# A change to a kernel

A Trainium2 kernel in Tile for eight cores. Each change is traced through the code before it is run; then its result is given, and at the end why.

## The inputs

From the reference program:

~~~python
D_MODEL = 2048
BATCH = 1
SEQ = 512
DEPTH = 1
GRID_W = 64
HEAD_DIM = 128
MIX_WIDTH = D_MODEL
NA_WIDTH = MIX_WIDTH // 2
DA_WIDTH = MIX_WIDTH - NA_WIDTH
NA_HEADS = NA_WIDTH // HEAD_DIM
DA_HEADS = DA_WIDTH // HEAD_DIM
DA_QK_DIM = HEAD_DIM // 2
NA_WIN_ROWS_MAX = 8
NA_WIN_COLS = 16
T5_BUCKETS = 32
T5_MAX_DIST = 128
D_FF = -(-8 * D_MODEL // (3 * 256)) * 256
Q_BLOCK = 128
EPS = 1e-6
PROJ_WIDTH = 3 * NA_WIDTH + 2 * DA_HEADS * 2 * DA_QK_DIM + DA_WIDTH
kernel_name = "hybrid_na_diffattn_adaln_block"
_drawn_inputs = setup_float32
def setup_float32(seed: int = 0) -> dict:
    key = jax.random.key(0)
    ks = jax.random.split(key, 20)
    f32 = jnp.float32
    D = D_MODEL
    nrm = lambda k, shape, s: jax.random.normal(k, shape, f32) * s
    return {
        "x": nrm(ks[0], (BATCH, SEQ, D), 1.0),
        "c": nrm(ks[1], (BATCH, D), 1.0),
        "w_ada": nrm(ks[2], (DEPTH, D, 6 * D), 0.5 * D ** -0.5),
        "b_ada": nrm(ks[3], (DEPTH, 6 * D), 0.01),
        "norm1_g": 1.0 + nrm(ks[4], (DEPTH, D), 0.02),
        "w_in": nrm(ks[5], (DEPTH, D, PROJ_WIDTH), D ** -0.5),
        "na_rpb": nrm(ks[6], (DEPTH, NA_HEADS, 2 * NA_WIN_ROWS_MAX - 1, 2 * NA_WIN_COLS - 1), 0.5),
        "na_out_g": 1.0 + nrm(ks[7], (DEPTH, NA_WIDTH), 0.02),
        "da_lambda": nrm(ks[8], (DEPTH, 4, DA_QK_DIM), 0.1),
        "da_subln_g": 1.0 + nrm(ks[9], (DEPTH, HEAD_DIM), 0.02),
        "t5_table": nrm(ks[10], (T5_BUCKETS, DA_HEADS), 0.5),
        "w_out": nrm(ks[11], (DEPTH, MIX_WIDTH, D), MIX_WIDTH ** -0.5),
        "norm2_g": 1.0 + nrm(ks[12], (DEPTH, D), 0.02),
        "w_gate": nrm(ks[13], (DEPTH, D, D_FF), D ** -0.5),
        "w_up": nrm(ks[14], (DEPTH, D, D_FF), D ** -0.5),
        "w_down": nrm(ks[15], (DEPTH, D_FF, D), D_FF ** -0.5),
        "final_g": 1.0 + nrm(ks[16], (D,), 0.02),
    }
def setup_float32(seed=0):
    import zlib
    import numpy as np
    out = dict(_drawn_inputs(seed))
    spreads = {}
    factors = {'b_ada': 3.978,
     'norm1_g': 8.0,
     'na_out_g': 8.0,
     'da_lambda': 5.745,
     'da_subln_g': 8.0,
     't5_table': 2.825,
     'norm2_g': 8.0,
     'final_g': 2.906}
    for name, (base, spread) in spreads.items():
        noise = np.random.default_rng([zlib.crc32(name.encode()), seed]).standard_normal(out[name].shape)
        drawn = base * np.exp(spread * noise) if base else spread * noise
        out[name] = __import__('jax').numpy.asarray(drawn.astype(out[name].dtype))
    for name, factor in factors.items():
        out[name] = (out[name] * factor).astype(out[name].dtype)
    return out
def setup_inputs():
    return {k: jnp.asarray(v).astype(jnp.bfloat16) for k, v in setup_float32(0).items()}
~~~

## The kernel

This version passes the check below. Parts that the changes do not touch are left out, as marked.

~~~python
import concourse.bass as bass
from concourse import mybir
BF = mybir.dt.bfloat16
HF = mybir.dt.float16
F32 = mybir.dt.float32
AF = mybir.ActivationFunctionType
OP = mybir.AluOpType
AX = mybir.AxisListType
EPS = 1e-6
NEG = -1.0e30
ALL = ("core_a", "core_b", "hbm")
T5_STARTS = [(-511, 15), (-90, 14), (-63, 13), (-45, 12), (-31, 11), (-22, 10), (-15, 9), (-11, 8),
# ... lines 13 to 15 left out
def input_shard_spec():
    return {
# ... lines 18 to 24 left out
        "w_down": (None, None, ALL),
        "final_g": (ALL,),
    }
def kernel(tc, ins, outs):
    nc = tc.nc
    V, S, G, T, Y = nc.vector, nc.scalar, nc.gpsimd, nc.tensor, nc.sync
    cores = [list(range(8))]
# ... lines 32 to 37 stand in the diff
    queue = []
    def load(dst, src, depth=4, after=None):
        i = Y.dma_start(out=dst, in_=src)
        if len(queue) >= depth:
            dep(i, queue[-depth])
        if after is not None:
# ... lines 44 to 50 stand in the diff
          PEo):
        NB = {"pj": 3, "sc": 2, "tr": 2, "mi": 1}
        def bank(shape, dt, name, tag="mi"):
            return ps.tile(shape, dt, name=name, tag=tag, bufs=NB[tag])
        MA = sb.tile([128, 8, 2], F32, name="MA")
        MB = sb.tile([128, 8, 2], F32, name="MB")
        M2 = sb.tile([128, 8, 4], F32, name="M2")
        ODA = sb.tile([128, 8, 512], BF, name="ODA", tag="r6", bufs=2)
        ONA = sb.tile([128, 8, 512], BF, name="ONA", tag="r6", bufs=2)
# ... lines 60 to 67 stand in the diff
            o = apos[0]
# ... lines 69 to 77 stand in the diff
                n = dst.shape[1]
                e = nhalf[:] if n == 1 else nhalf[:].to_broadcast([128, n])
                G.tensor_tensor(out=dst, in0=src, in1=e, op=OP.pow)
            def rsqrt_eps(dst, src, scale=1.0):
                V.tensor_scalar(out=dst, in0=src, scalar1=scale, scalar2=EPS, op0=OP.mult, op1=OP.add)
                pw(dst, dst)
            def gather(cc, k, dst, src, pat="R p f -> S p R f"):
                inc = cc.remote_dma_broadcast_einops(dst, src, remote_sem=cc.sems[k], repeat=pat)
                cc.wait_inc(cc.sems[k], inc, acquire=[dst])
# ... lines 87 to 92 stand in the diff
            brow2 = sb.tile([4, 256], BF, name="brow2")
            ad1 = [sb.tile([128, 16, 256], BF, name=f"ad1{s}", tag="r4", bufs=2) for s in range(2)]
            winv = ins["w_in"][0].rearrange("(k p) f -> p k f", p=128)
            SEG = [3072, 4096, 5120, 0, 1024, 2048]
            wi = sb.tile([128, 16, 6, 128], BF, name="wi", tag="r1", bufs=1)
            def load_wi(k0, k1, segs):
                for s in segs:
                    load(wi[:, k0:k1, s, :], winv[:, k0:k1, bass.ds(pid * 128 + SEG[s], 128)])
# ... lines 101 to 130 stand in the diff
            G.affine_select(out=ident[:], in_=onesb[:], pattern=[[-1, 128]], compare_op=OP.is_equal, fill=0.0,
                            base=0, channel_multiplier=1)
            id16 = sb.tile([128, 128], HF, name="id16")
            V.tensor_copy(out=id16[:], in_=ident[:])
            flip = sb.tile([128, 128], BF, name="flip")
            G.affine_select(out=flip[:], in_=onesb[:], pattern=[[1, 128]], compare_op=OP.is_equal, fill=0.0,
                            base=-127, channel_multiplier=1)
            onef = sb.tile([128, 1], F32, name="onef")
            V.memset(onef[:], 1.0)
            def spread(nm, parts, scale, n):
                sums = sb.tile([128, n], F32, name="su" + nm)
                V.tensor_reduce(out=sums[:], in_=parts, axis=AX.X, op=OP.add)
                rsqrt_eps(sums[:], sums[:], scale=scale)
                dia = sb.tile([128, n, 128], F32, name="di" + nm, tag="dia", bufs=1)
                pb_ = bank([128, n, 128], F32, "pb" + nm, "tr")
                for i in range(n):
                    V.tensor_scalar(out=dia[:, i], in0=ident[:], scalar1=sums[:, i:i + 1], scalar2=None, op0=OP.mult)
                    T.matmul(pb_[:, i], lhsT=onef[:].to_broadcast([128, 128]), rhs=dia[:, i], start=True, stop=True)
                return pb_[:].rearrange("p a b -> p (a b)")
# ... lines 150 to 158 left out
            V.tensor_scalar(out=ec[:], in0=ec[:], scalar1=1.0, scalar2=None, op0=OP.add)
            V.reciprocal(out=ec[:], in_=ec[:])
            cs = sb.tile([128, 16], HF, name="cs")
            V.tensor_tensor(out=cs[:], in0=pc[:, 0:16], in1=ec[:], op=OP.mult)
            gn1 = sb.tile([128, 16], F32, name="gn1")
            V.tensor_copy(out=gn1[:], in_=pc[:, 16:32])
            def gemv(dst, w, c0, br, bs, bh):
# ... lines 166 to 171 stand in the diff
                pm = bank([128, 2], F32, f"pm{s}")
                for h in range(2):
                    gemv(pm[:, h:h + 1], ad1[s], 128 * h, brow, s, h)
# ... lines 175 to 184 stand in the diff
                    if k % 3 == 1:
                        S.activation(xT[:, kt], xT[:, kt], AF.Identity, scale=a1[:, kt:kt + 1], bias=sh)
                    else:
                        V.tensor_scalar(out=xT[:, kt], in0=xT[:, kt], scalar1=a1[:, kt:kt + 1], scalar2=sh,
                                        op0=OP.mult, op1=OP.add)
            mod1(0)
# ... lines 191 to 256 stand in the diff
            V.tensor_reduce(out=lr[:], in_=lm[:], axis=AX.X, op=OP.add)
            le = sb.tile([128, 2], F32, name="le")
            S.activation(le[:], lr[:], AF.Exp)
            nlam = sb.tile([128, 1], F32, name="nlam")
            V.scalar_tensor_tensor(out=nlam[:], in0=le[:, 1:2], scalar=0.2, in1=le[:, 0:1], op0=OP.subtract, op1=OP.subtract)
            pqd, pkd = bank([128, 512], F32, "pqd", "pj"), bank([128, 512], F32, "pkd", "pj")
            pvd = bank([128, 4, 128], F32, "pvd", "pj")
# ... lines 264 to 282 left out
            gcol = sb.tile([128, 4], F32, name="gcol")
# ... lines 284 to 289 left out
            od = sb.tile([128, 512], BF, name="od")
# ... lines 291 to 293 left out
            def da_scores(qt):
                for m in range(2):
                    s_ = bank([128, 512], F32, f"sd{qt}{m}", "sc")
                    T.matmul(s_[:], lhsT=qd[64 * m:64 * m + 64, 128 * qt:128 * qt + 128], rhs=kd[64 * m:64 * m + 64, :],
                             start=True, stop=False)
                    T.matmul(s_[:], lhsT=flip[:], rhs=W5[:, 384 - 128 * qt:896 - 128 * qt], start=False, stop=True)
                    V.tensor_reduce(out=nmx[:, qt, m:m + 1], in_=s_[:], axis=AX.X, op=OP.max, negate=True)
                    S.activation(pbuf[m][qt % 2], s_[:], AF.Exp, bias=nmx[:, qt, m:m + 1], accum_out=sm[:, qt, m:m + 1])
            def da_mix(qt):
# ... lines 303 to 307 left out
                pt = bank([128, 4, 128], F32, f"ptd{qt}", "tr")
                first = None
                for k in range(4):
                    for m in range(2):
                        a = T.matmul(pt[:, k], lhsT=pbuf[m][qt % 2][:, 128 * k:128 * k + 128], rhs=d[:, m],
# ... lines 313 to 315 left out
                        elif m == 0:
                            dep(a, first, False)
                V.tensor_copy(out=aT[:, :, 128 * qt:128 * qt + 128], in_=pt[:])
# ... lines 319 to 336 stand in the diff
            kn_ = [0]
            def nk(n):
                for k in range(kn_[0], kn_[0] + n):
                    for p, s in ((pqn, 3), (pkn, 4), (pvn, 5)):
                        T.matmul(p[:], lhsT=wi[:, k, s], rhs=hT[:, k], start=(k == 0), stop=(k == 15))
# ... lines 342 to 365 stand in the diff
            vnT = at(512)
            S.activation(qn.rearrange("p (h r c) -> p h r c", h=8, r=8), pqn[:].rearrange("p (r h c) -> p h r c", r=8, h=8),
                         AF.Copy, scale=128.0 ** -0.5)
            V.tensor_copy(out=kn.rearrange("p (h r c) -> p h r c", h=8, r=8),
                          in_=pkn[:].rearrange("p (r h c) -> p h r c", r=8, h=8))
            S.copy(out=vnT.rearrange("p (h r c) -> p h r c", h=8, r=8), in_=pvn[:].rearrange("p (r h c) -> p h r c", r=8, h=8))
            nmn = sb.tile([128, 4], F32, name="nmn")
# ... lines 373 to 399 stand in the diff
            def na_scores(j):
                w = 128 if j == 0 else 256
                s_ = bank([128, 256], F32, f"sn{j}", "sc")
                if j == 0:
                    T.matmul(s_[0:64, 0:128], lhsT=qn[:, 0:64], rhs=kn[:, 0:128], start=True, stop=False)
                    T.matmul(s_[64:128, 0:128], lhsT=qn[:, 448:512], rhs=kn[:, 384:512], start=True, stop=False)
                    T.matmul(s_[0:64, 0:128], lhsT=flip[:, 0:64], rhs=BA, start=False, stop=True)
                    T.matmul(s_[64:128, 0:128], lhsT=flip[:, 64:128], rhs=BA, start=False, stop=True)
                else:
                    T.matmul(s_[:], lhsT=qn[:, 128 * j - 64:128 * j + 64], rhs=kn[:, 128 * j - 128:128 * j + 128],
                             start=True, stop=False)
# ... lines 411 to 432 stand in the diff
            xTo = sb.tile([128, 2, 512], BF, name="xTo")
            def mod2(i):
                a, j, bs = ((0, 0, 2), (0, 1, 4), (1, 0, 3))[i]
                for h in range(2):
                    gemv(pm2[:, 2 * i + h:2 * i + h + 1], ad2[a], 256 * j + 128 * h, brow2, bs - 2, h)
            def mod2_done():
# ... lines 439 to 445 stand in the diff
                    T.transpose(pt[:, t], xo[:, t, 128 * j:128 * j + 128], ident[:])
                V.tensor_copy(out=xTo[:, j], in_=pt[:].rearrange("p a b -> p (a b)"))
            base = sb.tile([128, 2, 512], F32, name="base", tag="k4")
            def da_base(th, j):
                pd = bank([128, 256], F32, f"pmd{th}{j}", "pj")
                for R in range(8):
                    T.matmul(pd[:], lhsT=wo[:, 8 + R, 128 * j:128 * j + 128], rhs=ODA[:, R, 256 * th:256 * th + 256],
# ... lines 453 to 501 stand in the diff
                pd = bank([128, 256], F32, f"pmn{th}{j}", "pj")
                for R in range(8):
                    T.matmul(pd[:], lhsT=wo[:, R, 128 * j:128 * j + 128], rhs=ONA[:, R, 256 * th:256 * th + 256],
                             start=(R == 0), stop=(R == 7))
                t_ = sb.tile([128, 256], F32, name=f"tm{th}{j}", tag="f1", bufs=3)
                V.scalar_tensor_tensor(out=t_[:], in0=pd[:], scalar=g1c[:, j:j + 1], in1=rn[:, 256 * th:256 * th + 256],
                                       op0=OP.mult, op1=OP.mult)
                V.tensor_tensor(out=x2p[:, th, j], in0=t_[:], in1=base[:, j, 256 * th:256 * th + 256], op=OP.add)
# ... lines 510 to 512 left out
            def x2_sums(th):
                psx = bank([128, 2], F32, f"psx{th}", "tr")
                colsum(psx, [sqx[th][:, 0], sqx[th][:, 1]], 2)
                sxc = sb.tile([128, 2], F32, name=f"sxc{th}")
                V.tensor_copy(out=sxc[:], in_=psx[:])
                gather(c1, 10 + th, S2R[:, th], sxc[:])
# ... lines 519 to 556 stand in the diff
                for k in range(16):
                    t_ = sb.tile([128, 256], BF, name=f"ht{th}{k}", tag="ht", bufs=3)
                    V.tensor_tensor(out=t_[:], in0=X2R[:, th, k // 2, k % 2], in1=r2[:], op=OP.mult)
                    if k % 2 == 0:
                        S.activation(h2[:, k, 256 * th:256 * th + 256], t_[:], AF.Identity,
                                     scale=M2[:, k // 2, k % 2:k % 2 + 1], bias=M2[:, k // 2, 2 + k % 2:3 + k % 2])
                    else:
                        V.tensor_scalar(out=h2[:, k, 256 * th:256 * th + 256], in0=t_[:],
# ... lines 565 to 571 stand in the diff
                    b = T.matmul(pt[:, 1], lhsT=w[:, 704 + 128 * i:832 + 128 * i], rhs=r, start=False, stop=(k == 15),
                                 skip_group_check=True)
                    if k == 0:
                        dep(b, a, False)
                else:
                    T.matmul(pt[:, 0], lhsT=gu5[:, k], rhs=r,
                             start=(k == 0), stop=(k == 15))
            def finish_ff(cc, k, pt, th, i):
                n = 128 if i < 5 else 64
                s_ = sb.tile([128, 256], BF, name=f"sl{th}{i}", tag="sl", bufs=2)
# ... lines 582 to 586 left out
                else:
# ... lines 588 to 590 left out
                    d0, d1 = FFb[th][0:64, 9:17], FFb[th][64:128, 8:16]
                    inc = cc.remote_dma_broadcast_einops(d0, f_[0:64], remote_sem=cc.sems[k], repeat="R p f -> S p R f")
                    inc += cc.remote_dma_broadcast_einops(d1, f_[0:64], remote_sem=cc.sems[k], repeat="R p f -> S p R f")
                    cc.wait_inc(cc.sems[k], inc, acquire=[d0, d1])
            make_h2(0)
            pts = [bank([128, 2, 256], F32, f"gu0{i}", ("pj", "pj", "pj", "sc")[i]) for i in range(4)]
# ... lines 597 to 619 stand in the diff
            for t in range(4):
                th, o = t // 2, 128 * (t % 2)
                pd = bank([128, 256], F32, f"pdn{t}", "pj")
                n = 0
                for i in range(5):
                    for R in range(8):
# ... lines 626 to 645 left out
~~~

## The check

Each version is built for the chip and then run in the instruction-level simulator with its race detector on. The run must end, and the outputs must be finite and agree with the reference within bounds. A version can fail by a data race, a semaphore race, a deadlock, NaN or inf, wrong values, a read of memory that it has not written, or a refusal by the build. The simulator fills memory that was never written with NaN and refuses most reads of bytes that still belong to an earlier tile. Tile gives a tile its slot at its first write; tiles of one tag take their slots in the order in which the code first writes them, while other ready work may be reordered; a deadlock over slots is found when the kernel is built. The race detector takes semaphore waits and drains, with what follows from them, as order. Queue order serves between TensorE's matmuls and transposes, except in the row-tile case below; on another engine it does not order a compute instruction's write after an earlier compute instruction's read, whatever the distance. It also counts as data races, when nothing orders them, two engines on one PSUM bank and 32-partition quadrant, reads included; two matmuls from different row tiles of one tiling mode into one bank and quadrant; and two Pool instructions in which different Q7 cores both read or both write the same 16 partitions, the cores being counted from each operand's start partition. A wait on an engine's compute instruction covers its earlier compute instructions. Most reads of SBUF or PSUM bytes last written under another tensor's name are refused, padding included.

## Change 1, to the kernel above

~~~diff
--- before.py
+++ after.py
@@ -32,6 +32,8 @@
     pid = Y.partition_id()
     out = outs[0][0]
     def dep(a, b, sync=True):
+        if not sync:
+            return
         tc.add_manual_dep(a.ins, b.ins.name, mybir.DependencyInfo(
             mybir.DependencyClass.Sync if sync else mybir.DependencyClass.NoSync,
             mybir.DependencyReason.DATA), reason="order")
@@ -44,7 +46,7 @@
             dep(i, after)
         queue.append(i)
         return i
-    PEo = tc.manual_schedule(engines={mybir.EngineType.PE})
+    PEo = tc.manual_schedule()
     with (tc.sbuf_pool(name="sb", bufs=1) as sb,
           tc.psum_pool(name="ps", bufs=1) as ps,
           tc.tile_pool(name="dr", bufs=1, space=bass.MemoryType.DRAM) as dr,
@@ -60,8 +62,6 @@
         SNA = sb.tile([128, 8, 4], F32, name="SNA")
         X2R = sb.tile([128, 2, 8, 2, 256], BF, name="X2R", tag="r7", bufs=1)
         S2R = sb.tile([128, 2, 8, 2], F32, name="S2R")
-        FFa = [sb.tile([128, 4, 8, 256], BF, name="FFa0")]
-        FFb = [sb.tile([128, 17, 256], BF, name="FFb0")]
         arena = sb.tile([128, 12736], BF, name="arena", tag="r5", bufs=1)
         apos = [0]
         def at(n, dt=HF):
@@ -69,9 +69,8 @@
             apos[0] += n
             assert apos[0] <= 12736
             return arena[:, o:o + n].bitcast(dt)
-        with tc.collective(replica_groups=cores, sems=18, stream="one",
-                           shared_outs=[MA[:], MB[:], M2[:], ODA[:], ONA[:], SNA[:], X2R[:], S2R[:],
-                                        FFa[0][:], FFb[0][:]]) as c1:
+        with tc.collective(replica_groups=cores, sems=12, stream="one",
+                           shared_outs=[MA[:], MB[:], M2[:], ODA[:], ONA[:], SNA[:], X2R[:], S2R[:]]) as c1:
             nhalf = sb.tile([128, 1], F32, name="nhalf")
             V.memset(nhalf[:], -0.5)
             def pw(dst, src):
@@ -87,6 +86,10 @@
             cg = sb.tile([32, 128], BF, name="cg")
             S.dma_start(out=cg[0:16, :], in_=ins["c"][0].rearrange("(k p) -> k p", p=128))
             S.dma_start(out=cg[16:32, :], in_=ins["norm1_g"][0].rearrange("(k p) -> k p", p=128))
+            trow = sb.tile([1, 32], BF, name="trow")
+            S.dma_start(out=trow[:], in_=ins["t5_table"][:, :].rearrange("a b -> b a"))
+            rp = sb.tile([15, 31], BF, name="rp")
+            S.dma_start(out=rp[:], in_=ins["na_rpb"][0, 0])
             wav = ins["w_ada"][0].rearrange("(k p) f -> p k f", p=128)
             poff = pid * 256 + (pid // 4) * 1024
             brow = sb.tile([2, 256], BF, name="brow")
@@ -101,30 +104,48 @@
             def load_ad1(s):
                 for h in range(2):
                     load(ad1[s][:, 8 * h:8 * h + 8], wav[:, 8 * h:8 * h + 8, bass.ds(poff + 1024 * s, 256)])
+            xa = sb.tile([128, 4, 2048], BF, name="xa", tag="r2", bufs=2)
+            xn = sb.tile([128, 4, 2048], HF, name="xn", tag="r2", bufs=2)
+            xv = ins["x"][0].rearrange("(t p) f -> p t f", p=128)
             load_ad1(0)
             for s in range(2):
                 Y.dma_start(out=brow[s:s + 1, :], in_=ins["b_ada"][:, bass.ds(poff + 1024 * s, 256)])
-            xa = sb.tile([128, 4, 2048], BF, name="xa", tag="r2", bufs=2)
-            xn = sb.tile([128, 4, 2048], HF, name="xn", tag="r2", bufs=2)
-            xv = ins["x"][0].rearrange("(t p) f -> p t f", p=128)
             for t in range(4):
                 load(xa[:, t], xv[:, t])
             load_wi(0, 4, range(3))
             load_ad1(1)
-            trow = sb.tile([1, 32], BF, name="trow")
-            Y.dma_start(out=trow[:], in_=ins["t5_table"][:, :].rearrange("a b -> b a"))
-            rp = sb.tile([15, 31], BF, name="rp")
-            Y.dma_start(out=rp[:], in_=ins["na_rpb"][0, 0])
             load_wi(4, 8, range(3))
             load_wi(8, 12, range(3))
             load_wi(12, 16, range(3))
-            lamt = sb.tile([128, 4, 64], BF, name="lamt")
-            Y.dma_start(out=lamt[:].rearrange("p a b -> p (a b)"),
-                        in_=ins["da_lambda"][:, :, :].rearrange("o a b -> o (a b)").to_broadcast([128, 256]))
-            grow = sb.tile([4, 128], BF, name="grow")
-            Y.dma_start(out=grow[0:2], in_=ins["norm2_g"][0].rearrange("(k p) -> k p", p=128))
-            Y.dma_start(out=grow[2:3], in_=ins["na_out_g"][:, :])
-            Y.dma_start(out=grow[3:4], in_=ins["da_subln_g"][:, :])
+            for hh in range(2):
+                load_wi(8 * hh, 8 * hh + 4, range(3, 6))
+                load_wi(8 * hh + 4, 8 * hh + 8, range(3, 6))
+            for s in range(2, 6):
+                Y.dma_start(out=brow2[s - 2:s - 1, :], in_=ins["b_ada"][:, bass.ds(pid * 256 + 2048 * s, 256)])
+            xo = sb.tile([128, 4, 256], BF, name="xo", tag="xo")
+            load(xo[:], xv[:, :, bass.ds(pid * 256, 256)])
+            ad2 = [sb.tile([128, 16, 512], BF, name="ad2a", tag="ffa"), sb.tile([128, 16, 256], BF, name="ad2b", tag="ffb")]
+            def load_ad2(t, j, s):
+                for h in range(2):
+                    load(t[:, 8 * h:8 * h + 8, 256 * j:256 * j + 256], wav[:, 8 * h:8 * h + 8, bass.ds(pid * 256 + 2048 * s, 256)])
+            load_ad2(ad2[0], 0, 2)
+            load_ad2(ad2[0], 1, 4)
+            load_ad2(ad2[1], 0, 3)
+            wo = sb.tile([128, 16, 256], BF, name="wo", tag="r4", bufs=2)
+            wov = ins["w_out"][0].rearrange("(k p) f -> p k f", p=128)
+            for h in (1, 0):
+                load(wo[:, 8 * h:8 * h + 8], wov[:, 8 * h:8 * h + 8])
+            gu = [sb.tile([128, 5, 1408], BF, name=f"gu{q}", tag="r2", bufs=2) for q in range(2)]
+            gu.append(sb.tile([128, 6, 1408], BF, name="gu2", tag="r1", bufs=1))
+            wgv = ins["w_gate"][0].rearrange("(k p) f -> p k f", p=128)
+            wuv = ins["w_up"][0].rearrange("(k p) f -> p k f", p=128)
+            def load_gu(q, k0, n, depth):
+                k = 5 * q + k0
+                load(gu[q][:, k0:k0 + n, 0:704], wgv[:, k:k + n], depth)
+                load(gu[q][:, k0:k0 + n, 704:1408], wuv[:, k:k + n], depth)
+            for q in range(2):
+                load_gu(q, 0, 2, 4)
+                load_gu(q, 2, 3, 4)
             onesb = sb.tile([128, 128], BF, name="onesb")
             V.memset(onesb[:], 1.0)
             ident = sb.tile([128, 128], BF, name="ident")
@@ -166,6 +187,39 @@
                 for k in range(16):
                     T.matmul(dst, lhsT=w[:, k, c0:c0 + 128], rhs=cs[:, k:k + 1], start=(k == 0), stop=False)
                 T.matmul(dst, lhsT=br[:, 128 * bh:128 * bh + 128], rhs=ident[0:br.shape[0], bs:bs + 1], start=False, stop=True)
+            Fr = sb.tile([1, 1024], BF, name="Fr", tag="row", bufs=1)
+            for (s0, b), (s1, _) in zip(T5_STARTS[:-1], T5_STARTS[1:]):
+                V.tensor_copy(out=Fr[:, s0 + 511:s1 + 511], in_=trow[:, b:b + 1].to_broadcast([1, s1 - s0]))
+            V.memset(Fr[:, 1023:1024], 0.0)
+            PB = sb.tile([15, 48], BF, name="PB")
+            V.memset(PB[:], NEG)
+            V.tensor_copy(out=PB[:, 15:31], in_=rp[:, 7:23])
+            Fd = dr.tile([1, 1024], BF, name="Fd")
+            Pd = dr.tile([15, 48], BF, name="Pd")
+            EB = dr.tile([16, 15, 32], BF, name="EB")
+            EA = dr.tile([2, 8, 15, 16], BF, name="EA")
+            W5 = at(896, BF)
+            tB = at(256, BF).rearrange("p (a b) -> p a b", a=8)
+            tA = at(128, BF).rearrange("p (a b) -> p a b", a=8)
+            BB = at(256, BF)
+            BA = at(128, BF)
+            pda, rda, eb, ea, fda = Pd[:], ins["na_rpb"][0, 0], EB[:], EA[:], Fd[:]
+            def tables(n):
+                if n == 0:
+                    S.dma_start(out=Fd[:], in_=Fr[:])
+                    S.dma_start(out=Pd[:], in_=PB[:])
+                    for h in range(2):
+                        S.dma_start(out=EA[h], in_=bass.AP(rda.tensor, rda.offset + 8 - 8 * h, [[1, 8], [31, 15], [1, 16]]))
+                elif n == 1:
+                    S.dma_start(out=W5, in_=bass.AP(fda.tensor, fda.offset, [[1, 128], [1, 896]]))
+                    S.dma_start(out=EB[:], in_=bass.AP(pda.tensor, pda.offset, [[1, 16], [48, 15], [1, 32]]))
+                    for h in range(2):
+                        S.dma_start(out=tA[64 * h:64 * h + 64].rearrange("p a b -> p (a b)"),
+                                    in_=bass.AP(ea.tensor, ea.offset + (1 - h) * 8 * 240, [[16, 8], [240, 8], [1, 128]]))
+                else:
+                    for h in range(2):
+                        S.dma_start(out=tB[64 * h:64 * h + 64].rearrange("p a b -> p (a b)"),
+                                    in_=bass.AP(eb.tensor, eb.offset + h * 8 * 480, [[32, 8], [480, 8], [1, 256]]))
             a1 = sb.tile([128, 16], F32, name="a1")
             def mod1(s):
                 M = (MA, MB)[s]
@@ -175,10 +229,10 @@
                 mp = sb.tile([128, 2], F32, name=f"mp{s}")
                 V.tensor_copy(out=mp[:], in_=pm[:])
                 gather(c1, s, M[:], mp[:])
+            def modulate(s):
+                M = (MA, MB)[s]
                 V.scalar_tensor_tensor(out=a1[:, 8 * s:8 * s + 8], in0=M[:, 4:8, :].rearrange("p a b -> p (a b)"), scalar=1.0,
                                        in1=gn1[:, 8 * s:8 * s + 8], op0=OP.add, op1=OP.mult)
-            def modulate(s):
-                M = (MA, MB)[s]
                 for k in range(8):
                     kt = 8 * s + k
                     sh = M[:, k // 2, (k % 2):(k % 2) + 1]
@@ -191,66 +245,57 @@
             xT = sb.tile([128, 16, 512], HF, name="xT", tag="r3", bufs=1)
             ms = sb.tile([128, 4, 2], F32, name="ms")
             rx = sb.tile([128, 4], F32, name="rx")
-            for t in range(4):
-                S.activation(xn[:, t, 0:1024], xa[:, t, 0:1024], AF.Square, scale=2048.0 ** -0.5, accum_out=ms[:, t, 0:1])
-                V.tensor_tensor_reduce(out=xn[:, t, 1024:2048], in0=xa[:, t, 1024:2048], in1=xa[:, t, 1024:2048],
+            CA = 1280
+            def x_stat(t):
+                S.activation(xn[:, t, 0:CA], xa[:, t, 0:CA], AF.Square, scale=2048.0 ** -0.5, accum_out=ms[:, t, 0:1])
+                V.tensor_tensor_reduce(out=xn[:, t, CA:2048], in0=xa[:, t, CA:2048], in1=xa[:, t, CA:2048],
                                        scale=1.0 / 2048, scalar=0.0, op0=OP.mult, op1=OP.add, accum_out=ms[:, t, 1:2])
+            def x_rs(t):
                 V.tensor_scalar(out=rx[:, t:t + 1], in0=ms[:, t, 0:1], scalar1=ms[:, t, 1:2], scalar2=EPS, op0=OP.add, op1=OP.add)
                 pw(rx[:, t:t + 1], rx[:, t:t + 1])
+            def x_tr(t):
                 V.tensor_scalar(out=xn[:, t], in0=xa[:, t], scalar1=rx[:, t:t + 1], scalar2=None, op0=OP.mult)
                 for h in range(2):
-                    pt = bank([128, 8, 128], HF, f"pt{t}{h}", "tr")
+                    pt = bank([128, 8, 128], HF, f"pt{t}{h}", ("tr", "sc")[h])
                     for k in range(8):
                         T.transpose(pt[:, k], xn[:, t, (8 * h + k) * 128:(8 * h + k + 1) * 128], id16[:])
-                    if h == 0:
-                        V.tensor_copy(out=xT[:, 8 * h:8 * h + 8, 128 * t:128 * t + 128], in_=pt[:])
-                    else:
-                        S.copy(out=xT[:, 8 * h:8 * h + 8, 128 * t:128 * t + 128], in_=pt[:])
+                    xp.append(pt)
+            def x_ev(t):
+                V.tensor_copy(out=xT[:, 0:8, 128 * t:128 * t + 128], in_=xp[2 * t][:])
+                S.copy(out=xT[:, 8:16, 128 * t:128 * t + 128], in_=xp[2 * t + 1][:])
+            xp = []
+            x_stat(0)
+            x_rs(0)
+            tables(0)
+            x_stat(1)
+            x_tr(0)
+            x_rs(1)
+            x_ev(0)
+            x_stat(2)
+            x_tr(1)
+            x_rs(2)
+            tables(1)
+            x_ev(1)
+            x_stat(3)
+            x_tr(2)
+            x_rs(3)
+            x_ev(2)
+            x_tr(3)
+            x_ev(3)
             modulate(0)
             mod1(1)
+            tables(2)
+            lamt = sb.tile([128, 4, 64], BF, name="lamt")
+            S.dma_start(out=lamt[:].rearrange("p a b -> p (a b)"),
+                        in_=ins["da_lambda"][:, :, :].rearrange("o a b -> o (a b)").to_broadcast([128, 256]))
+            grow = sb.tile([4, 128], BF, name="grow")
+            S.dma_start(out=grow[0:2], in_=ins["norm2_g"][0].rearrange("(k p) -> k p", p=128))
+            S.dma_start(out=grow[2:3], in_=ins["na_out_g"][:, :])
+            S.dma_start(out=grow[3:4], in_=ins["da_subln_g"][:, :])
             modulate(1)
             hT = xT
-            Fr = sb.tile([1, 1024], BF, name="Fr", tag="row", bufs=2)
-            for (s0, b), (s1, _) in zip(T5_STARTS[:-1], T5_STARTS[1:]):
-                G.tensor_copy(out=Fr[:, s0 + 511:s1 + 511], in_=trow[:, b:b + 1].to_broadcast([1, s1 - s0]))
-            G.memset(Fr[:, 1023:1024], 0.0)
-            Fd = dr.tile([1, 1024], BF, name="Fd")
-            Y.dma_start(out=Fd[:], in_=Fr[:])
-            W5 = at(896, BF)
-            fda = Fd[:]
-            Y.dma_start(out=W5, in_=bass.AP(fda.tensor, fda.offset, [[1, 128], [1, 896]]))
-            PB = sb.tile([15, 48], BF, name="PB")
-            G.memset(PB[:], NEG)
-            G.tensor_copy(out=PB[:, 15:31], in_=rp[:, 7:23])
-            Pd = dr.tile([15, 48], BF, name="Pd")
-            Y.dma_start(out=Pd[:], in_=PB[:])
-            Rd = dr.tile([15, 31], BF, name="Rd")
-            Y.dma_start(out=Rd[:], in_=rp[:])
-            tB = at(256, BF).rearrange("p (a b) -> p a b", a=8)
-            tA = at(128, BF).rearrange("p (a b) -> p a b", a=8)
-            pda, rda = Pd[:], Rd[:]
-            EB = dr.tile([16, 15, 32], BF, name="EB")
-            EA = dr.tile([2, 8, 15, 16], BF, name="EA")
-            Y.dma_start(out=EB[:], in_=bass.AP(pda.tensor, pda.offset, [[1, 16], [48, 15], [1, 32]]))
-            for h in range(2):
-                Y.dma_start(out=EA[h], in_=bass.AP(rda.tensor, rda.offset + 8 - 8 * h, [[1, 8], [31, 15], [1, 16]]))
-            eb, ea = EB[:], EA[:]
-            for h in range(2):
-                Y.dma_start(out=tB[64 * h:64 * h + 64].rearrange("p a b -> p (a b)"),
-                            in_=bass.AP(eb.tensor, eb.offset + h * 8 * 480, [[32, 8], [480, 8], [1, 256]]))
-                Y.dma_start(out=tA[64 * h:64 * h + 64].rearrange("p a b -> p (a b)"),
-                            in_=bass.AP(ea.tensor, ea.offset + (1 - h) * 8 * 240, [[16, 8], [240, 8], [1, 128]]))
-            BB = at(256, BF)
             G.tensor_copy(out=BB.rearrange("p (h r c) -> p h r c", r=8, c=8), in_=tB.rearrange("p r (h c) -> p h r c", c=8))
-            BA = at(128, BF)
             G.tensor_copy(out=BA.rearrange("p (h r c) -> p h r c", r=8, c=8), in_=tA.rearrange("p r (h c) -> p h r c", c=8))
-            for hh in range(2):
-                load_wi(8 * hh, 8 * hh + 4, range(3, 6))
-                load_wi(8 * hh + 4, 8 * hh + 8, range(3, 6))
-            for s in range(2, 6):
-                Y.dma_start(out=brow2[s - 2:s - 1, :], in_=ins["b_ada"][:, bass.ds(pid * 256 + 2048 * s, 256)])
-            xo = sb.tile([128, 4, 256], BF, name="xo", tag="xo")
-            load(xo[:], xv[:, :, bass.ds(pid * 256, 256)])
             lm = sb.tile([128, 2, 64], F32, name="lm", tag="f1", bufs=3)
             lr = sb.tile([128, 2], F32, name="lr")
             V.tensor_tensor(out=lm[:], in0=lamt[:, 0:4:2], in1=lamt[:, 1:4:2], op=OP.mult)
@@ -319,18 +364,19 @@
             obuf = [at(128) for _ in range(2)]
             ssd = sb.tile([128, 4], F32, name="ssd")
             obs = {}
+            pos = {}
             def da_out(qt):
                 po = bank([128, 128], F32, f"po{qt}", "mi")
                 for k in range(4):
                     T.matmul(po[:], lhsT=aT[:, k, 128 * qt:128 * qt + 128], rhs=vd[:, k], start=(k == 0), stop=(k == 3))
+                S.activation(obuf[qt % 2], po[:], AF.Square, scale=128.0 ** -0.5, accum_out=ssd[:, qt:qt + 1])
+                rsqrt_eps(ssd[:, qt:qt + 1], ssd[:, qt:qt + 1])
+                pos[qt] = po
+            def da_fin(qt):
                 ob = obuf[qt % 2]
-                S.activation(ob, po[:], AF.Square, scale=128.0 ** -0.5, accum_out=ssd[:, qt:qt + 1])
-                rsqrt_eps(ssd[:, qt:qt + 1], ssd[:, qt:qt + 1])
-                V.tensor_scalar(out=ob, in0=po[:], scalar1=ssd[:, qt:qt + 1], scalar2=None, op0=OP.mult)
-                obs[qt] = ob
-            def da_fin(qt):
+                V.tensor_scalar(out=ob, in0=pos[qt][:], scalar1=ssd[:, qt:qt + 1], scalar2=None, op0=OP.mult)
                 pt = bank([128, 128], HF, f"pto{qt}", "tr")
-                T.transpose(pt[:], obs[qt], id16[:])
+                T.transpose(pt[:], ob, id16[:])
                 V.tensor_scalar(out=od[:, 128 * qt:128 * qt + 128], in0=pt[:], scalar1=g08[:, 0:1], scalar2=None, op0=OP.mult)
             pqn, pkn = bank([128, 512], F32, "pqn", "pj"), bank([128, 512], F32, "pkn", "pj")
             pvn = bank([128, 512], F32, "pvn", "pj")
@@ -342,24 +388,34 @@
                 kn_[0] += n
             nk(1)
             da_scores(0)
-            nk(3)
+            nk(2)
             da_scores(1)
             nk(2)
             da_mix(0)
             nk(1)
             da_out(0)
-            nk(1)
             da_mix(1)
             nk(1)
+            da_scores(2)
             da_fin(0)
+            nk(1)
             da_out(1)
-            da_scores(2)
-            nk(3)
+            nk(2)
             da_fin(1)
             gather(c1, 3, ODA[:, :, 0:256], od[:, 0:256])
             da_scores(3)
-            nk(4)
+            nk(1)
             da_mix(2)
+            nk(1)
+            da_out(2)
+            nk(1)
+            da_mix(3)
+            da_fin(2)
+            nk(1)
+            da_out(3)
+            nk(2)
+            da_fin(3)
+            gather(c1, 4, ODA[:, :, 256:512], od[:, 256:512])
             qn = at(512)
             kn = at(512)
             vn = at(512).rearrange("p (a b) -> p a b", a=4)
@@ -373,27 +429,19 @@
             smn = sb.tile([128, 4], F32, name="smn")
             rsn = sb.tile([128, 4], F32, name="rsn")
             pon = bank([128, 512], F32, "pon", "pj")
-            ad2 = [sb.tile([128, 16, 512], BF, name=f"ad2{s}", tag="r2", bufs=2) for s in range(2)]
-            def load_ad2(s):
-                i, j = {2: (0, 0), 4: (0, 1), 3: (1, 0), 5: (1, 1)}[s]
-                for h in range(2):
-                    load(ad2[i][:, 8 * h:8 * h + 8, 256 * j:256 * j + 256],
-                         wav[:, 8 * h:8 * h + 8, bass.ds(pid * 256 + 2048 * s, 256)])
-            for s in (2, 4, 3):
-                load_ad2(s)
-            wo = sb.tile([128, 16, 256], BF, name="wo", tag="r4", bufs=2)
-            wov = ins["w_out"][0].rearrange("(k p) f -> p k f", p=128)
-            for h in (1, 0):
-                load(wo[:, 8 * h:8 * h + 8], wov[:, 8 * h:8 * h + 8])
-            load_ad2(5)
-            gu = [sb.tile([128, 8, 1408], BF, name="gu0", tag="r1", bufs=1), sb.tile([128, 8, 1408], BF, name="gu1", tag="r5", bufs=1)]
-            wgv = ins["w_gate"][0].rearrange("(k p) f -> p k f", p=128)
-            wuv = ins["w_up"][0].rearrange("(k p) f -> p k f", p=128)
-            for k in range(0, 16, 2):
-                load(gu[k // 8][:, k % 8:k % 8 + 2, 0:704], wgv[:, k:k + 2])
-                load(gu[k // 8][:, k % 8:k % 8 + 2, 704:1408], wuv[:, k:k + 2])
+            load_gu(2, 0, 2, 3)
+            load_gu(2, 2, 2, 3)
+            load_gu(2, 4, 2, 3)
             gfb = sb.tile([128, 256], BF, name="gfb")
             Y.dma_start(out=gfb[:], in_=ins["final_g"][:].rearrange("(o f) -> o f", o=1).to_broadcast([128, 256]))
+            wd = [sb.tile([128, 11, 256], BF, name=f"wd{q}", tag=("r4" if q < 2 else "r6"), bufs=2) for q in range(4)]
+            wdv = ins["w_down"][0]
+            def load_wd(q):
+                for R in (2 * q, 2 * q + 1):
+                    z = R % 2
+                    load(wd[q][:, 5 * z:5 * z + 5], wdv[704 * R:704 * R + 640].rearrange("(i p) f -> p i f", p=128))
+                    load(wd[q][64 * z:64 * z + 64, 10], wdv[704 * R + 640:704 * R + 704])
+            load_wd(0)
             pnb = [at(256) for _ in range(4)]
             pTn = [at(256).rearrange("p (a b) -> p a b", a=2) for _ in range(4)]
             dgn = [at(128) for _ in range(4)]
@@ -411,22 +459,28 @@
                     T.matmul(s_[:], lhsT=flip[:], rhs=BB, start=False, stop=True)
                 V.tensor_reduce(out=nmn[:, j:j + 1], in_=s_[:, 0:w], axis=AX.X, op=OP.max, negate=True)
                 S.activation(pnb[j][:, 0:w], s_[:, 0:w], AF.Exp, bias=nmn[:, j:j + 1], accum_out=smn[:, j:j + 1])
-            def na_rest(j):
+            def na_mix(j):
                 w = 128 if j == 0 else 256
                 V.reciprocal(out=rsn[:, j:j + 1], in_=smn[:, j:j + 1])
                 V.tensor_scalar(out=dgn[j], in0=id16[:], scalar1=rsn[:, j:j + 1], scalar2=None, op0=OP.mult)
                 pt = bank([128, 2, 128], F32, f"ptn{j}", "tr")
                 for b in range(w // 128):
                     T.matmul(pt[:, b], lhsT=pnb[j][:, 128 * b:128 * b + 128], rhs=dgn[j], start=True, stop=True)
+                V.tensor_copy(out=pTn[j][:, 0:w // 128], in_=pt[:, 0:w // 128])
+            sqn = sb.tile([128, 512], BF, name="sqn", tag="sq", bufs=2)
+            def na_out(j):
                 pT = pTn[j]
-                V.tensor_copy(out=pT[:, 0:w // 128], in_=pt[:, 0:w // 128])
                 if j == 0:
                     T.matmul(pon[:, 0:64], lhsT=vn[:, 0], rhs=pT[:, 0, 0:64], start=True, stop=True)
                     T.matmul(pon[:, 448:512], lhsT=vn[:, 3], rhs=pT[:, 0, 64:128], start=True, stop=True)
+                    sl = [slice(0, 64), slice(448, 512)]
                 else:
                     for b in range(2):
                         T.matmul(pon[:, 128 * j - 64:128 * j + 64], lhsT=vn[:, j - 1 + b], rhs=pT[:, b],
                                  start=(b == 0), stop=(b == 1))
+                    sl = [slice(128 * j - 64, 128 * j + 64)]
+                for z in sl:
+                    S.activation(sqn[:, z], pon[:, z], AF.Square)
             pm2 = bank([128, 6], F32, "pm2", "pj")
             g1c = sb.tile([128, 2], F32, name="g1c")
             m2p = sb.tile([128, 4], F32, name="m2p")
@@ -439,7 +493,6 @@
                 V.tensor_copy(out=g1c[:], in_=pm2[:, 0:2])
                 V.scalar_tensor_tensor(out=m2p[:, 0:2], in0=pm2[:, 2:4], scalar=1.0, in1=gcol[:, 0:2], op0=OP.add, op1=OP.mult)
                 V.tensor_copy(out=m2p[:, 2:4], in_=pm2[:, 4:6])
-                gather(c1, 2, M2[:], m2p[:])
             def xown(j):
                 pt = bank([128, 4, 128], BF, f"pxo{j}", "tr")
                 for t in range(4):
@@ -453,49 +506,50 @@
                              start=(R == 0), stop=(R == 7))
                 V.scalar_tensor_tensor(out=base[:, j, 256 * th:256 * th + 256], in0=pd[:], scalar=g1c[:, j:j + 1],
                                        in1=xTo[:, j, 256 * th:256 * th + 256], op0=OP.mult, op1=OP.add)
-            xown(0)
-            xown(1)
+            mod2(0)
+            na_scores(0)
+            na_scores(1)
             pvt = bank([128, 4, 128], HF, "pvt", "tr")
             for b in range(4):
                 T.transpose(pvt[:, b], vnT[:, 128 * b:128 * b + 128], id16[:])
             S.copy(out=vn, in_=pvt[:])
-            na_scores(0)
-            na_scores(1)
-            mod2(0)
-            da_out(2)
-            na_rest(0)
             na_scores(2)
-            da_mix(3)
-            na_rest(1)
+            na_mix(0)
+            na_mix(1)
             na_scores(3)
             mod2(1)
-            da_fin(2)
-            na_rest(2)
-            da_out(3)
+            na_out(0)
+            na_out(1)
+            na_mix(2)
             mod2(2)
+            na_mix(3)
+            na_out(2)
+            xown(0)
+            na_out(3)
             mod2_done()
-            na_rest(3)
             onp = sb.tile([128, 512], BF, name="onp")
             pn_nat = pon[:].rearrange("p (h r c) -> p r h c", h=8, r=8)
             on_nat = onp[:].rearrange("p (r h c) -> p r h c", r=8, h=8)
-            sqn = sb.tile([128, 512], BF, name="sqn", tag="sq", bufs=2)
-            sq_nat = sqn[:].rearrange("p (r h c) -> p r h c", r=8, h=8)
-            for th in range(2):
-                V.tensor_scalar(out=on_nat[:, 4 * th:4 * th + 4], in0=pn_nat[:, 4 * th:4 * th + 4],
-                                scalar1=gcol[:, 2:3], scalar2=None, op0=OP.mult)
-                gather(c1, 5 + th, ONA[:, :, 256 * th:256 * th + 256], onp[:, 256 * th:256 * th + 256])
-            S.activation(sq_nat, pn_nat, AF.Square)
-            da_fin(3)
-            gather(c1, 4, ODA[:, :, 256:512], od[:, 256:512])
+            V.tensor_scalar(out=on_nat[:, 0:4], in0=pn_nat[:, 0:4], scalar1=gcol[:, 2:3], scalar2=None, op0=OP.mult)
+            S.activation(on_nat[:, 4:8], pn_nat[:, 4:8], AF.Copy, scale=gcol[:, 2:3])
+            gather(c1, 5, ONA[:, :, 0:256], onp[:, 0:256])
             psn = bank([128, 4], F32, "psn", "tr")
             colsum(psn, [sqn[:]], 4)
             snc = sb.tile([128, 4], F32, name="snc")
             V.tensor_copy(out=snc[:], in_=psn[:])
             gather(c1, 7, SNA[:], snc[:])
+            gather(c1, 6, ONA[:, :, 256:512], onp[:, 256:512])
+            gather(c1, 2, M2[:], m2p[:])
+            xown(1)
             da_base(0, 0)
             da_base(0, 1)
+            ad2c = sb.tile([128, 16, 256], BF, name="ad2c", tag="ffb")
+            load_ad2(ad2c, 0, 5)
+            da_base(1, 0)
+            da_base(1, 1)
             rn = sb.tile([128, 512], F32, name="rn")
-            V.tensor_copy(out=rn[:], in_=spread("n", SNA[:].rearrange("p r t -> p t r"), 1.0 / 1024, 4))
+            pbn = spread("n", SNA[:].rearrange("p r t -> p t r"), 1.0 / 1024, 4)
+            V.tensor_copy(out=rn[:].rearrange("p (r h c) -> p r h c", r=8, h=8), in_=pbn.rearrange("p (h r c) -> p r h c", h=8, r=8))
             x2p = sb.tile([128, 2, 2, 256], BF, name="x2p")
             sqx = [sb.tile([128, 2, 256], BF, name=f"sqx{th}", tag="sq", bufs=2) for th in range(2)]
             def na_proj(th, j):
@@ -519,38 +573,41 @@
             na_proj(0, 0)
             na_proj(0, 1)
             x2_send(0)
-            da_base(1, 0)
-            da_base(1, 1)
+            na_proj(1, 0)
             x2_sums(0)
-            na_proj(1, 0)
             na_proj(1, 1)
             x2_send(1)
             pg2 = bank([128, 256], F32, "pg2")
-            for k in range(16):
-                T.matmul(pg2[:], lhsT=cs[:, k:k + 1].to_broadcast([128, 128]), rhs=ad2[1][:, k, 256:512], start=(k == 0), stop=False)
+            for k in range(8):
+                T.matmul(pg2[:], lhsT=cs[:, k:k + 1].to_broadcast([128, 128]), rhs=ad2c[:, k], start=(k == 0), stop=False)
+            x2_sums(1)
+            for k in range(8, 16):
+                T.matmul(pg2[:], lhsT=cs[:, k:k + 1].to_broadcast([128, 128]), rhs=ad2c[:, k], start=False, stop=False)
             T.matmul(pg2[:], lhsT=ident[0:4, 3:4].to_broadcast([4, 128]), rhs=brow2[:], start=False, stop=True)
             g2b = sb.tile([128, 256], F32, name="g2b")
             V.tensor_copy(out=g2b[:], in_=pg2[:])
-            x2_sums(1)
+            for q in range(1, 4):
+                load_wd(q)
+            sdum = sb.tile([128, 1], F32, name="sdum")
+            S.activation(sdum[:], onef[:], AF.Silu)
             x2t = sb.tile([128, 4, 256], BF, name="x2t", tag="xo")
             def x2_tok(t):
                 pt = bank([128, 2, 128], BF, f"px{t}", "tr")
                 for j in range(2):
                     T.transpose(pt[:, j], x2p[:, t // 2, j, 128 * (t % 2):128 * (t % 2) + 128], ident[:])
                 V.tensor_copy(out=x2t[:, t], in_=pt[:].rearrange("p a b -> p (a b)"))
-            x2_tok(0)
-            x2_tok(1)
+        FFa = [sb.tile([128, 4, 8, 256], BF, name="FFa0", tag="ffa")]
+        FFb = [sb.tile([128, 17, 256], BF, name="FFb0", tag="ffb")]
+        FF1 = sb.tile([128, 49, 256], BF, name="FF1", tag="r5", bufs=1)
+        FFa.append(FF1[:, 0:32].rearrange("p (i r) f -> p i r f", i=4))
+        FFb.append(FF1[:, 32:49])
+        with tc.collective(replica_groups=cores, sems=12, stream="one", shared_outs=[FFa[0][:], FFb[0][:], FF1[:]]) as c2:
             h2 = sb.tile([128, 16, 512], BF, name="h2", tag="r3", bufs=1)
-            wd = [sb.tile([128, 11, 256], BF, name=f"wd{q}", tag=("r4" if q < 2 else "r6"), bufs=2) for q in range(4)]
-            wdv = ins["w_down"][0]
-            for R in range(8):
-                z = R % 2
-                load(wd[R // 2][:, 5 * z:5 * z + 5], wdv[704 * R:704 * R + 640].rearrange("(i p) f -> p i f", p=128))
-                load(wd[R // 2][64 * z:64 * z + 64, 10], wdv[704 * R + 640:704 * R + 704])
             gu5 = sb.tile([128, 16, 128], BF, name="gu5", tag="k4")
-            for q in range(2):
+            for q in range(3):
+                n = gu[q].shape[1]
                 for z in range(2):
-                    G.tensor_copy(out=gu5[:, 8 * q:8 * q + 8, 64 * z:64 * z + 64], in_=gu[q][:, :, 640 + 704 * z:704 + 704 * z])
+                    G.tensor_copy(out=gu5[:, 5 * q:5 * q + n, 64 * z:64 * z + 64], in_=gu[q][:, :, 640 + 704 * z:704 + 704 * z])
             def make_h2(th):
                 r2 = sb.tile([128, 256], HF, name=f"r2b{th}", tag="r2b")
                 V.tensor_copy(out=r2[:], in_=spread(f"x{th}", S2R[:, th].rearrange("p r t -> p t r"), 1.0 / 2048, 2))
@@ -565,7 +622,7 @@
                                         scalar1=M2[:, k // 2, k % 2:k % 2 + 1], scalar2=M2[:, k // 2, 2 + k % 2:3 + k % 2],
                                         op0=OP.mult, op1=OP.add)
             def mm(pt, th, i, k):
-                w = gu[k // 8][:, k % 8]
+                w = gu[min(k // 5, 2)][:, k - 5 * min(k // 5, 2)]
                 r = h2[:, k, 256 * th:256 * th + 256]
                 if i < 5:
                     a = T.matmul(pt[:, 0], lhsT=w[:, 128 * i:128 * i + 128], rhs=r, start=(k == 0), stop=(k == 15))
@@ -597,23 +654,21 @@
             for k in range(16):
                 for i in range(4):
                     mm(pts[i], 0, i, k)
+                if k == 7:
+                    make_h2(1)
             for i in range(4):
-                finish_ff(c1, 12 + i, pts[i], 0, i)
-            def rest(cc, k0, th, i):
+                finish_ff(c2, i, pts[i], 0, i)
+            def rest(th, i):
                 pt = bank([128, 2, 256], F32, f"gu{th}{i}", "sc" if i % 2 == 0 else "pj")
                 for k in range(16):
                     mm(pt, th, i, k)
-                finish_ff(cc, k0, pt, th, i)
-            rest(c1, 16, 0, 4)
-            make_h2(1)
-            x2_tok(2)
-            x2_tok(3)
-            rest(c1, 17, 0, 5)
-        FFa.append(sb.tile([128, 4, 8, 256], BF, name="FFa1", tag="r2", bufs=2))
-        FFb.append(sb.tile([128, 17, 256], BF, name="FFb1", tag="r2", bufs=2))
-        with tc.collective(replica_groups=cores, sems=6, stream="one", shared_outs=[FFa[1][:], FFb[1][:]]) as c2:
+                finish_ff(c2, 6 * th + i, pt, th, i)
+            rest(0, 4)
+            rest(0, 5)
+            for t in range(4):
+                x2_tok(t)
             for i in range(6):
-                rest(c2, i, 1, i)
+                rest(1, i)
         FIN = sb.tile([128, 4, 8, 129], F32, name="FIN", tag="r7", bufs=1)
         ot = sb.tile([128, 4, 2048], BF, name="ot", tag="r3", bufs=1)
         with tc.collective(replica_groups=cores, sems=4, stream="one", shared_outs=[FIN[:]]) as c3:
~~~

### Trace

1. Hunks in order.
 - `dep`: returns at once when `sync` is false. `manual_schedule()` now names no engines.
 - `FFa`/`FFb` leave the head of the kernel. c1 goes from 18 to 12 semaphores with shorter `shared_outs`.
 - `trow` and `rp` are loaded on S.
 - Loads: the Y loads of `wi` segments 3 to 5, `brow2`, `xo`, `ad2` (tags ffa, ffb), `wo` (r4) and `gu0`, `gu1` (r2) move ahead of all compute. `gu2` takes r1.
 - Tables: the bias tables become `tables(n)`, with DMAs on S and copies on V. `Rd` is gone.
 - x stage: split into `x_stat`, `x_rs`, `x_tr`, `x_ev`. PSUM tags are tr and sc.
 - DA: `da_out`/`da_fin` are re-cut and the `nk` counts change.
 - NA: `na_rest` becomes `na_mix` and `na_out`, with squares taken per slice. `rn` is copied through rearranged views.
 - Tail: `ad2c` (ffb), early `wd` loads, c2 with 12 semaphores, `FF1` in r5, `gu` cut 5/5/6.

2. Do the dropped NoSync edges matter? The one in `mm`, `dep(b, a, False)`, orders two TensorE matmuls into one bank, where the first carries `start`. PE was already under manual schedule, and the code writes `a` before `b`. The Trainium skill's TensorE page says matmuls start and complete in program order. The `start` of `a` therefore precedes `b`, provided PE is still covered by the argument-free call.

3. Semaphore indices. In c1, the gathers use 0 to 7, `8 + th` and `10 + th`, so the highest is 11 of 12. In c2, `6 * th + i` runs 0 to 5, then 6 to 11, of 12. Both fit.

4. Sizes per partition.
 - r2: `xa` is 4·2048·2 = 16384 B, and `gu0` is 5·1408·2 = 14080 B.
 - r1: `wi` is 24576 B, and `gu2` is 16896 B.
 - r5: `arena` is 25472 B, and `FF1` is 49·256·2 = 25088 B.
 - ffa: `ad2a` and `FFa0` are both 16384 B.
 - ffb: `FFb0` is 8704 B, and `ad2b` is 8192 B.
 No tag grows through these tiles, and the old separate FF tiles become the ffa and ffb slots.

5. Tables. `EA` now reads `ins["na_rpb"][0, 0]` with row 31. For h = 0 the last element is 8 + 7 + 14·31 + 15 = 464 of 465, in range. `Fr` is filled by V from `trow`, and its column 1023 by the memset, before `tables(0)`. `EB` and `W5` read `Pd` and `Fd` after those DMAs, and Tile tracks both tiles. `BB` and `BA` are read after the G copies.

6. Slots of r4, `bufs=2`. First writes in code order: `ad1[0]`, `ad1[1]`, `wo`, `wd0`, `wd1`. `wo` waits for `mod1(0)` to finish with `ad1[0]`, and nothing in `mod1(0)` needs `wo`. `wd0` waits for `mod1(1)`. `wd1` is loaded after the `na_proj` calls that end the use of `wo`. No cycle.

7. Slots of r2, `bufs=2`. The tiles are `xa`, `xn`, `gu0`, `gu1`. The calls stand in that order, but a slot is given at the first write, so the writes must be listed:
 - `load(xa[:, t], xv[:, t])`, t = 0: first write of `xa`, slot A.
 - `load_gu(q, 0, 2, 4)`, q = 0: first write of `gu0`.
 - the same line, q = 1: first write of `gu1`.
 - `x_stat(0)`, far below: `S.activation(xn[:, t, 0:CA], ...)`, first write of `xn`.
 The order of first writes is thus xa, gu0, gu1, xn. The earlier version had no other r2 writer between `xa` and `xn`; its `ad2` came after both were finished.

8. Can that order be satisfied? `xa` holds A and `gu0` takes B. `gu1` then needs A or B.
 - A is freed after the last reader of `xa`, which is `x_tr(3)`: `V.tensor_scalar(out=xn[:, t], in0=xa[:, t], ...)`. It writes `xn`, so `xn` must already have a slot. But `xn` is fourth, behind `gu1`.
 - B is freed after the last reader of `gu0`, the matmuls in `mm` and the `gu5` copy. Those need `h2`, which descends from `xT`, filled by `x_ev` from transposes of `xn`.
 So `gu1` waits for `xa` or `gu0`, both wait for `xn`, and `xn` waits behind `gu1`. The cycle closes.

9. Could `xn` be placed before `gu0`, because Y stands at `wo` until `mod1(0)` releases `ad1[0]`, while S could run `x_stat(0)` once `xa[:, 0]` has landed? In time that would happen, and the slots would then go xa, xn, gu0, gu1 without a cycle. But first writes of one tag follow the code's write order; only other ready work may move. The `gu0` loads stand above `x_stat(0)`, so `xn` may not overtake them. The early `tile()` call of `xn` reserves nothing.

10. Other tags, for the same inversion. ffb: `ad2b`, then `ad2c` after `mod2(2)`, then `FFb0`; in step. r1: `wi`, then `gu2` after the last `nk`. r3: `xT`, then `h2`, then `ot`. r6: `ODA`, `ONA`, then `wd2`, `wd3` after `na_proj`. r5: `arena`, then `FF1`. None inverts.

11. PSUM tag mi, `bufs=1`: `da_fin` now reads `po` late, so is `po1` blocked? `da_fin(0)` stands before `da_out(1)`, `da_fin(1)` before `da_out(2)`, `da_fin(2)` before `da_out(3)`. `pbuf[m][0]` is rewritten by `da_scores(2)` after `da_mix(0)`, and `[1]` by `da_scores(3)` after `da_mix(1)`. `nk` totals 1+2+2+1+1+1+2+1+1+1+1+2 = 16, as needed.

12. `pon`: S squares slices while PE writes others in the same bank. The accesses are to one tile in one bank, which Tile serializes. The sum over `sqn` is in h, r, c order. V and S both read `pon` for `on_nat`; same bank, serialized likewise.

13. Weighing. Semaphores, sizes and bank reuse close. The r2 cycle does not depend on timing if first writes keep code order, and it is found when the kernel is built, before anything runs. The one escape is a scheduler that hands `xn` its slot by readiness. Forecast: a slot deadlock over r2 among `xa`, `gu0`, `gu1` and `xn`.

Verdict before the run: it deadlocks (chance of passing: 33 in 100).

### Result

The version deadlocked.

~~~text
concourse.bass_interp.DeadlockException: Deadlock detected!
Tile gu1_186 (needed by I-192, InstDMACopy from kernel.py::42) is waiting for a slot of tag 'r2' of pool 'sb' (bufs=2); all of that tag's slots are held by gu0_185, xa_132.
If the tiles on a line above must be live at the same time, raise bufs= for their tag or give some of them another tag.
Core 0, ins I-193, InstDMACopy from kernel.py::42 deadlocked waiting for instruction I-192, InstDMACopy from kernel.py::42 to start in instruction I-193
Core 0, ins I-194, InstDMACopy from kernel.py::42 deadlocked waiting for instruction I-193, InstDMACopy from kernel.py::42 to start in instruction I-194
Core 0, ins I-299, InstActivation from kernel.py::250 deadlocked waiting for instruction I-192, InstDMACopy from kernel.py::42 to start in instruction I-299
Core 0, ins I-300, InstCustomDveAnt from kernel.py::251 deadlocked waiting for instruction I-192, InstDMACopy from kernel.py::42 to start in instruction I-300
Core 0, ins I-301, InstTensorScalarPtr from kernel.py::254 deadlocked waiting for instruction I-299, InstActivation from kernel.py::250 to complete in instruction I-301
Core 0, ins I-301, InstTensorScalarPtr from kernel.py::254 deadlocked waiting for instruction I-300, InstCustomDveAnt from kernel.py::251 to complete in instruction I-301
Core 0, ins I-302, InstTensorTensor from kernel.py::79 deadlocked waiting for instruction I-301, InstTensorScalarPtr from kernel.py::254 to complete in instruction I-302
Core 0, ins I-303, InstDMACopy from kernel.py::209 deadlocked waiting for instruction I-299, InstActivation from kernel.py::250 to start in instruction I-303
Core 0, ins I-304, InstDMACopy from kernel.py::210 deadlocked waiting for instruction I-303, InstDMACopy fr
~~~

## Trying a fix

Steps 7 to 9 found this fault: `gu1_186`, needed by I-192, waits for tag 'r2' (bufs=2), held by `gu0_185` and `xa_132`, while I-299 at line 250 waits behind it. A repair must let `xn` be written first; moving the load loop does so without more memory.

~~~diff
--- before.py
+++ after.py
@@ -144,7 +144,4 @@
                 load(gu[q][:, k0:k0 + n, 0:704], wgv[:, k:k + n], depth)
                 load(gu[q][:, k0:k0 + n, 704:1408], wuv[:, k:k + n], depth)
-            for q in range(2):
-                load_gu(q, 0, 2, 4)
-                load_gu(q, 2, 3, 4)
             onesb = sb.tile([128, 128], BF, name="onesb")
             V.memset(onesb[:], 1.0)
@@ -283,4 +280,7 @@
             x_tr(3)
             x_ev(3)
+            for q in range(2):
+                load_gu(q, 0, 2, 4)
+                load_gu(q, 2, 3, 4)
             modulate(0)
             mod1(1)
~~~

First writes of r2 become xa, xn, gu0, gu1, and both earlier tiles have their last use above the moved loads, so neither wait leads back to Y. The loads stay ahead of every other Y load that follows, and no size or semaphore count changes. The risk is a second fault hidden by the build stop: argument-free `manual_schedule()`, dropped NoSync edges, or the reordered gathers and FF tiles, parts of which rest on left-out lines. Chance of passing: 77 in 100.

The patched version passed the check.

The run confirms that first-write order over r2 was the fault; in simulation only, not on a chip. It does not prove any other hunk alone. The "must" before the patch is too strong: enough further slots, or another tag for `gu0` and `gu1`, would also break this cycle, at the price of memory; neither was run. The patch cures the fault for the check and adds no wait between instructions by hand. It gives up the place of the `gu0` and `gu1` loads above the x stage; the other early loads stay. By the code, a place just after `x_stat(0)` would also put `xn` before `gu0`; it was not run.

## Why change 1 failed

The rule that decides is Tile's: a tile takes its slot at its first write, and tiles of one tag are first written in the order in which the code writes them. The check states it, and the refusal at build bears it out. Before the change, the lines were protected by the place of the next r2 writers: the `ad2` loads stood after the last uses of `xa` and `xn`, so no r2 load could come between those two.

On a chip. The build stops while the instructions are being ordered, so no program exists and nothing reaches a chip.

The trace in hindsight. The forecast was right, and by the real cause. Steps 7 and 8 decided it. Step 9's doubt, whether `xn` could overtake the `gu` loads, is settled by the failing run: the first square in `x_stat(0)` was held behind the `gu1` load.

Two clauses are too wide. In step 8, "Those need `h2`" holds for the matmuls in `mm` only: the `gu5` copies read `gu` and do not read `h2`. The matmuls alone keep `gu0` from being released, so the cycle stands. In step 1, the loads do not move ahead of all compute, since `V.memset(nhalf[:], -0.5)` still stands above them; nothing in the verdict turns on it.

Step 2 rested on the condition that PE "is still covered by the argument-free call", which it could not check, since the builder's default is not printed. The patched version keeps that call and the early return in `dep`, so neither fails the check. The lines behind the closings of steps 6, 10, 11 and 12 stand unchanged in the patched version, which passed.

To carry over. When a prefetch load is moved up, list for its tag the first writes, not the `tile()` calls, in code order. Where no slot is free for the load, check that at least one tile holding a slot can be released without anything that must wait behind the load, such as a tile of the tag that is first written after it or, where `manual_schedule` orders its queue, a later load in that queue.
